# A change to a kernel

A Trainium2 kernel in raw Bass. Each change is traced through the code before it is run; then its result is given, and at the end why.

## The inputs

From the reference program:

~~~python
D_MODEL = 1024
BATCH = 1
SEQ = 256
DEPTH = 1
N_META = 16
BLOCK_Q = 128
EPS = 1e-6
MLA_HEADS = 8
MLA_Q_RANK = 256
MLA_KV_RANK = 256
MLA_NOPE_DIM = 64
MLA_ROPE_DIM = 32
MLA_V_DIM = 64
MLA_QK_DIM = MLA_NOPE_DIM + MLA_ROPE_DIM
ROPE_THETA = 10000.0
DIFF_HEADS = 4
DIFF_HEAD_DIM = 64
DIFF_V_DIM = 2 * DIFF_HEAD_DIM
DIFF_QK_WIDTH = DIFF_HEADS * 2 * DIFF_HEAD_DIM
DIFF_V_WIDTH = DIFF_HEADS * DIFF_V_DIM
NUM_BUCKETS = 32
MAX_DISTANCE = 128
_S1 = MLA_Q_RANK
_S2 = _S1 + MLA_KV_RANK
_S3 = _S2 + MLA_ROPE_DIM
_S4 = _S3 + DIFF_QK_WIDTH
_S5 = _S4 + DIFF_QK_WIDTH
IN_WIDTH = _S5 + DIFF_V_WIDTH
IN_SPLITS = (_S1, _S2, _S3, _S4, _S5)
MIX_WIDTH = MLA_HEADS * MLA_V_DIM + DIFF_V_WIDTH
PEER_HEADS = 8
PEER_N_KEYS = 128
PEER_N_EXPERTS = PEER_N_KEYS * PEER_N_KEYS
PEER_TOPK = 16
PEER_QUERY_DIM = 256
PEER_SUBKEY_DIM = PEER_QUERY_DIM // 2
PEER_CHUNK = 128
MEM_LEN = 256
HEAD_DIM = 64
CONV_CH = D_MODEL // 4
MOBA_WIDTH = D_MODEL // 2
GLA_WIDTH = D_MODEL // 4
def setup_inputs(seed=0):
    out = dict(first_inputs(seed))
    for name, value in second_inputs(seed + 1).items():
        if name != "x":
            out[name + "_2"] = value
    return out
def setup_inputs(seed=0):
    import zlib
    import numpy as np
    out = dict(_drawn_inputs(seed))
    spreads = {}
    factors = {'mla_q_norm': 5.27,
     'mla_kv_norm': 4.521,
     'mla_qk_norm_q': 5.222,
     'mla_qk_norm_k': 5.171,
     'sc_conv_b_2': 6.914,
     'gla_b_gate_2': 8.0,
     'gla_norm_g_2': 4.787,
     'norm_xattn_g_2': 8.0,
     'norm_mem_g_2': 8.0,
     'ffn_conv_b_2': 27.752,
     'norm_ffn_g_2': 8.0}
    for name, (base, spread) in spreads.items():
        noise = np.random.default_rng([zlib.crc32(name.encode()), seed]).standard_normal(out[name].shape)
        drawn = base * np.exp(spread * noise) if base else spread * noise
        out[name] = __import__('jax').numpy.asarray(drawn.astype(out[name].dtype))
    for name, factor in factors.items():
        out[name] = (out[name] * factor).astype(out[name].dtype)
    return out
~~~

## The kernel

This version passes the check below. Parts that the changes do not touch are left out, as marked.

~~~python
from contextlib import ExitStack
import math
import numpy as np
import concourse.bass as bass
from concourse import mybir
F32 = mybir.dt.float32
F32R = mybir.dt.float32r
BF16 = mybir.dt.bfloat16
U32 = mybir.dt.uint32
ALU = mybir.AluOpType
ACT = mybir.ActivationFunctionType
AX = mybir.AxisListType
P = 128
D = 1024
KT = D // P
NQ = 256
N_META = 16
NK = NQ + N_META
EPS = 1e-6
NEG = -1e30
RING = 4
LOADS_AHEAD = RING + 2
QK, NOPE, ROPE, HEADS = 96, 64, 32, 8
DH = 4
LAMBDA_INIT = 0.8 - 0.6 * math.exp(0.0)
BUCKETS, MAX_DIST = 32, 128
# ... lines 27 to 37 left out
B_IN = 0
# ... lines 39 to 60 left out
for _name, _n in (("ident", 128), ("iota", 128), ("blk64", 128), ("rot", QK), ("cos", NK), ("sin", NK),
                  ("mask", 2 * NK), ("bucket", LINE), ("rel", 2 * NQ), ("gmask", CHUNK), ("gblk", 256)):
# ... lines 63 to 73 stand in the diff
class At:
    def __init__(self, first, i=0, stride=0):
        self.first, self.i, self.stride = first, i, stride
    def plus(self, k):
        return At(self.first + k, self.i, self.stride)
    def mod(self, m):
        assert self.stride % m == 0
        return self.first % m
    def div(self, m):
        assert self.stride % m == 0
        return self.value(self.first // m, self.stride // m)
    def value(self, first=None, stride=None):
        first = self.first if first is None else first
        stride = self.stride if stride is None else stride
        return first + self.i * stride if stride else first
def build(nc, dram):
    ctx = ExitStack()
    with ctx:
# ... lines 92 to 94 left out
        def sem(name):
            if name not in sems:
                sems[name] = ctx.enter_context(nc.semaphore(name))
            return sems[name]
        raw = sb("raw", [P, RING, D])
        w_hi = sb("w_hi", [P, RING, D], F32R)
        w_lo = sb("w_lo", [P, RING, D], F32R)
# ... lines 102 to 104 left out
        kept = sb("kept", [P, N_CONSTS_KEPT])
        ones = sb("ones", [P, P])
        eps = sb("eps", [P, 8])
        kv_mem = sb("kv_mem", [P, RING, NQ])
        a_out = kv_mem
        route_t = sb("route_t", [P, 3, NQ])
# ... lines 111 to 116 stand in the diff
        def area(*shape, rows=P):
            size = int(np.prod(shape))
            a = big[0:rows, cursor[0]:cursor[0] + size]
            cursor[0] += size
            assert cursor[0] <= NKEYS * NQ, cursor[0]
# ... lines 122 to 125 left out
        sq = area(KT * NK)
        xf = area(KT * NK)
        rt = area(NK)
        rb = area(NK)
# ... lines 130 to 137 left out
        cst = area(N_CONSTS - N_CONSTS_KEPT)
        mem_t = res
        h_t = area(KT, NK)
        k_mem = kv_mem[:, 0:2, :]
        v_mem = kv_mem[:, 2:4, :]
        proj = area(9, NK)
        w_uq = area(2, HEADS * QK)
        w_ukv = area(2, HEADS * 128)
# ... lines 146 to 151 stand in the diff
        rope_a = acc_sb[0:QK, :].rearrange("p (h n) -> p h n", h=HEADS)
        scaled = work[:, :, :, :, :].rearrange("p a b c d -> p (a b c d)").bitcast(BF16)[:, 0:3072].rearrange(
            "p (g r a b) -> p g r a b", g=2, r=3, a=4)
        spare = work[:, :, :, :, :].rearrange("p a b c d -> p (a b c d)")
        v_mla = spare[:, 0:3 * 512].rearrange("p (t n) -> p t n", t=3)
# ... lines 157 to 163 left out
        head_of = area(HEADS * QK)
        map_of = area(2 * DH * 64)
        one_in = area(15)
        two_in = area(14)
        pair_in = area(14)
# ... lines 169 to 175 stand in the diff
        rope_sq = d_sq[NOPE:QK, DH * (NQ + NK):]
        bias = area(DH, 2, NK)
        rel_in = area(DH, rows=BUCKETS)
# ... lines 179 to 181 left out
        cursor[0] = common
# ... lines 183 to 199 left out
        cursor[0] = common
# ... lines 201 to 243 left out
        def pcol(name, k=0, rows=P):
            return par[0:rows, PARAMS[name][0] + k:PARAMS[name][0] + k + 1]
# ... lines 246 to 251 left out
        E_MODEL, E_QK, E_64, E_SUB, E_ONE = (eps[:, i:i + 1] for i in range(5))
# ... lines 253 to 256 left out
        def flat2(a):
            return a.rearrange("p a b -> p (a b)")
# ... lines 259 to 265 left out
        M_IN = 0
# ... lines 267 to 274 left out
        R_ATTN, R_MEM, R_PEER, R_MIX, R_XATTN, R_FFN, R_FINAL = range(7)
# ... lines 276 to 305 left out
        def key_tiles(u):
            at = 0
# ... lines 308 to 329 left out
            return sem(f"lo_{owner}"), n.value(before + 1, per)
        block = ctx.enter_context(nc.Block())
# ... lines 332 to 338 stand in the diff
            def next_load(n):
                if B_MEM <= n.first - RING < B_OUT:
                    sp.wait_ge(sem("block_used"), n.first - RING + 1)
                else:
                    sp.wait_ge(*rest_taken(n.plus(-RING)))
                load(n)
            def early(w):
                return (w // 2 if w % 2 else None) if w < 4 * PH else w - 2 * PH
            def store(c, m):
# ... lines 348 to 358 stand in the diff
            for k in range(B_BESIDE - B_EARLY):
                next_load(At(B_EARLY + LOADS_AHEAD + k))
                store(At(2 * PH + k), At(M_QUERY + 4 * PH + k + 1))
            with sp.Fori(0, EARLY_G // RING - 2) as i:
# ... lines 363 to 398 left out
        def _(pool):
            def lo(n):
                pool.wait_ge(sem("hi_done"), n.value(taken(n.first)))
# ... lines 402 to 404 left out
            def los(a, b):
                for n in range(a, b):
                    if lo_owner(n) == "pool":
                        lo(At(n))
            def norm_lo(r, T):
                for k in range(1, KT, 2):
                    pool.wait_ge(sem("rms_hi"), KT * (operands(r) - 1) + k + 1)
                    pool.tensor_tensor(x_k(1, k, T), xf[:, k * T:(k + 1) * T], x_k(0, k, T).bitcast(F32), ALU.subtract
                                       ).then_inc(sem("x_odd"), 1)
# ... lines 414 to 417 left out
                    pool.wait_ge(sem("rms_squares"), KT * r + k + 1)
# ... lines 419 to 424 left out
            def normalise(a, b):
                for u in range(a, b):
# ... lines 427 to 430 left out
                    for t in range(2):
                        s = scores_sb[:, u % 3, t, 0:seen(u, t)]
                        ins = pool.tensor_tensor(s, s, row_inv[:, u % 3, t:t + 1].to_broadcast([P, seen(u, t)]), ALU.mult)
                    ins.then_inc(sem("probs_normed"), 1)
            pool.memset(ones[:, :], 1.0).then_inc(sem("ones_set"), 1)
            for i, v in enumerate((EPS, QK * EPS, 64 * EPS, EPS / (1 - LAMBDA_INIT) ** 2, 1.0)):
                ins = pool.memset(eps[:, i:i + 1], v)
            ins.then_inc(sem("eps_set"), 1)
            pool.memset(one_in, 0.0)
            pool.memset(pair_in, 0.0)
# ... lines 441 to 452 stand in the diff
            pool.tensor_tensor(rope_a[:, :, 0:NQ], q_mla,
                               con("cos", QK, cst)[:, N_META:NK].unsqueeze(1).to_broadcast([QK, HEADS, NQ]),
                               ALU.mult).then_inc(sem("rope_cos"), 1)
            los(B_IN + 9, B_MEM)
            pool.wait_ge(sem("bias_loaded"), 16 * 2 * DH)
            pool.tensor_tensor(
                bias, bias, con("mask", at=cst).rearrange("p (t k) -> p t k", t=2).unsqueeze(1).to_broadcast([P, DH, 2, NK]),
                ALU.add).then_inc(sem("bias_ready"), 1)
# ... lines 461 to 486 left out
            pool.wait_ge(sem("x_odd"), KT // 2 * operands(R_XATTN))
# ... lines 488 to 492 left out
        def _(act):
# ... lines 494 to 497 left out
                    act.wait_ge(sem("block_used"), n.plus(1 - RING).value())
                act.activation(w_hi[:, s, :], raw[:, s, :], ACT.Copy).then_inc(sem("hi_done"), 1)
            ahead = [0]
            def his(upto):
                while ahead[0] < min(upto, N_BLOCKS):
                    if lo_owner(ahead[0]):
                        hi(At(ahead[0]))
                    ahead[0] += 1
            def evacuate(n, m, dst, rows=P, T=NQ, scale=1.0):
                act.wait_ge(sem("block_used"), n + 1)
                act.activation(dst, ps[0:rows, m % 2, 0:T], ACT.Copy, scale=scale).then_inc(sem("bank_free"), 1)
            def squares(src, k, T, n=1):
                act.activation(sq[:, k * T:(k + n) * T], src, ACT.Square).then_inc(sem("rms_squares"), n)
            def sqrt_table():
                act.activation(eps[:, 5:6], eps[:, 4:5], ACT.Sqrt)
# ... lines 513 to 544 stand in the diff
                    act.wait_ge(sem("line_stored"), 16 * h)
                act.activation(line[:, 0:LINE // 2], ps[:, 4, 0:LINE // 2], ACT.Copy)
                act.activation(line[:, LINE // 2:LINE], ps[:, 5, 0:LINE - LINE // 2], ACT.Copy).then_inc(sem("line_ready"), 1)
                act.wait_ge(sem("line_ready"), h + 1)
                act.dma_start(scratch[h, 0:P], line).then_inc(sem("line_stored"), 16)
            def evacuate_in(j):
                his(B_IN + j + 3)
                act.wait_ge(sem("block_used"), B_IN + j + 1)
                b = ps[:, (M_IN + j) % 2]
                if j == 4:
                    act.activation(rope_sq, b[NOPE:QK, 0:NK], ACT.Square)
                    ins = act.activation(rope_k, b[NOPE:QK, 0:NK], ACT.Copy, scale=pcol("qkk")[NOPE:QK])
                elif 5 <= j < 9:
                    act.activation(dq_sq[:, j - 5, :], b[:, N_META:NK], ACT.Square)
                    ins = act.activation(dqn[:, j - 5, :], b[:, N_META:NK], ACT.Copy, scale=pcol("dq"))
                elif 9 <= j < 13:
                    act.activation(dk_sq[:, j - 9, :], b[:, 0:NK], ACT.Square)
                    ins = act.activation(dkn[:, j - 9, :], b[:, 0:NK], ACT.Copy, scale=pcol("dk"))
                else:
                    ins = act.activation(proj[:, j if j < 4 else j - 8, :], b[:, 0:NK], ACT.Copy)
                ins.then_inc(sem("bank_free"), 1)
            def lat_squares(w):
                src, n = ((proj[:, 0:2, N_META:NK], NQ), (proj[:, 2:4, :], NK))[w]
                act.wait_ge(sem("bank_free"), M_IN + 2 * w + 2)
                act.activation(lat_sq[:, w * 2 * NQ:w * 2 * NQ + 2 * n].rearrange("p (a b) -> p a b", a=2), src,
                               ACT.Square).then_inc(sem("lat_squares"), 1)
# ... lines 571 to 578 stand in the diff
                act.activation(v_mla[0:rows, t, :], ps[0:rows, 2 + t % 2, :], ACT.Copy).then_inc(sem("v_ready"), 1)
            def k_out(w):
                act.wait_ge(sem("k_product"), w + 1)
                act.activation(sq[0:NOPE, 4 * w * NK:4 * (w + 1) * NK].rearrange("p (h n) -> p h n", h=4),
# ... lines 583 to 608 stand in the diff
            evacuate_in(6)
            act.wait_ge(sem("line_stored"), 16 * DH)
            for h in range(DH):
                for t in range(2):
# ... lines 613 to 618 stand in the diff
            evacuate_in(8)
            v_out(2)
            evacuate_in(9)
            k_out(0)
            evacuate_in(10)
# ... lines 624 to 626 left out
            act.activation(rk[0:8, 0, :], ps[0:8, 3, 0:NK], ACT.Sqrt, scale=1.0 / QK, bias=E_MODEL[0:8]).then_inc(sem("k_root"), 1)
            evacuate_in(12)
            act.wait_ge(sem("q_sum"), 1)
            for w, e in enumerate((E_QK, E_64)):
                at = q_sums + 16 * w
# ... lines 632 to 643 left out
                    act.wait_ge(sem("block_used"), B_MEM + j + 1)
# ... lines 645 to 652 left out
            def soft(u):
                act.wait_ge(sem("max_ready"), u + 1)
                kind, h = units[u]["kind"], units[u]["head"]
                for t in range(2):
# ... lines 657 to 659 left out
                    ins = act.activation(s, src, ACT.Exp, scale=rq[:, 0, t, h:h + 1] if kind == "mla" else 1.0,
                                         bias=row_max[:, u % 3, t:t + 1], accum_out=row_sum[:, u % 3, t:t + 1])
# ... lines 662 to 678 left out
                act.wait_ge(sem("block_used"), B_OUT2)
# ... lines 680 to 702 left out
            act.activation(sub_r, ps[0:8, 0, 0:NQ], ACT.Sqrt, scale=1.0 / (P * (1 - LAMBDA_INIT) ** 2),
                           bias=E_SUB[0:8]).then_inc(sem("sub_root"), 1)
# ... lines 705 to 711 left out
                act.wait_ge(sem("bank_free"), M_OUT + j + 1)
# ... lines 713 to 719 left out
                act.wait_ge(sem("block_used"), m.plus(B_QUERY - M_QUERY + 1).value())
                if c.first >= RING:
                    act.wait_ge(sem(f"early_stored{c.mod(RING)}"), c.div(RING) * 16)
                act.activation(a_out[:, c.mod(RING), :], ps[:, m.mod(2), 0:NQ], ACT.Gelu).then_inc(sem("bank_free"), 1)
# ... lines 724 to 752 left out
                act.wait_ge(sem("block_used"), d.value(B_PEER + max(2 * d.first, 1), 2 * d.stride))
# ... lines 754 to 768 left out
            act.wait_ge(sem("block_used"), B_IN2 - 3)
# ... lines 770 to 774 left out
            act.dma_start(cst2, dram["consts"][:, N_CONSTS_KEPT:]).then_inc(sem("cst2_loaded"), 16)
# ... lines 776 to 782 left out
            act.wait_ge(sem("block_used"), B_IN2 - 2)
# ... lines 784 to 802 left out
            for n in range(NCH):
                last = csum[:, CHUNK * n + CHUNK - 1:CHUNK * n + CHUNK]
                act.activation(e_end[:, CHUNK * n:CHUNK * n + CHUNK], csum[:, CHUNK * n:CHUNK * n + CHUNK], ACT.Exp,
                               scale=-1.0, bias=last)
# ... lines 807 to 809 left out
            act.wait_ge(sem("bank_free"), M_IN2 + 7)
# ... lines 811 to 832 left out
                act.wait_ge(sem("bank_free"), M_OUT2 + j + 1)
                squares(res[:, j, :], j, NQ)
            act.wait_ge(sem("block_used"), B_XQ)
# ... lines 836 to 843 left out
                act.wait_ge(sem("bank_free"), M_XO + b + 1)
# ... lines 845 to 850 left out
            def taps(p):
                for half, buf in enumerate((conv_a, conv_g)):
                    act.wait_ge(sem("bank_free"), p.value(M_FFN + 2 * p.first + half + 1, 2 * p.stride))
                    if half == 0 and p.first >= 2:
                        act.wait_ge(sem("act_used"), p.value(NKEYS + p.first - 1))
                    act.activation(buf[:, p.mod(2), :], up_out[:, half, p.mod(2), :], ACT.Identity, scale=pvar("cw", 6, 3 * half + 2, p),
                                   bias=pvar("cb", 2, half, p)).then_inc(sem("tap_done"), 1)
# ... lines 858 to 877 left out
            for f in range(2):
                at = slice(4 * f * NQ, 4 * (f + 1) * NQ)
                act.wait_ge(sem("rms_xf"), normed(R_FINAL) + 4 * f + 4)
# ... lines 881 to 883 left out
        def _(dve):
            steps = [0]
            def step(ins):
                steps[0] += 1
                ins.then_inc(sem("dve_step"), 1)
                dve.wait_ge(sem("dve_step"), steps[0])
            def lo(n):
                dve.wait_ge(sem("hi_done"), n.value(taken(n.first)))
# ... lines 892 to 895 left out
            def los(upto):
                while ahead[0] < min(upto, N_BLOCKS):
                    if lo_owner(ahead[0]) == "dve":
                        lo(At(ahead[0]))
                    ahead[0] += 1
            def norm(r, src, gain, T, operand=True):
                dve.wait_ge(sem("rms_root"), r + 1)
                step(dve.reciprocal(rb[:, 0:T], rt[:, 0:T]))
                def lower(k):
                    dve.wait_ge(sem("rms_hi"), KT * (operands(r) - 1) + k + 1)
                    dve.tensor_tensor(x_k(1, k, T), xf[:, k * T:(k + 1) * T], x_k(0, k, T).bitcast(F32), ALU.subtract
                                      ).then_inc(sem("x_even"), 1)
                for k in range(KT):
                    dve.scalar_tensor_tensor(out=xf[:, k * T:(k + 1) * T], in0=src[:, k, :], scalar=pcol(gain, k),
                                             in1=rb[:, 0:T], op0=ALU.mult, op1=ALU.mult).then_inc(sem("rms_xf"), 1)
                    if operand and k % 2:
                        lower(k - 1)
            def gained_lo(r, gain, tiles=range(KT)):
                for k in tiles:
                    dve.wait_ge(sem("rms_hi"), KT * (operands(r) - 1) + k + 1)
                    dve.scalar_tensor_tensor(out=x_k(1, k, NQ), in0=res[:, k, :], scalar=pcol(gain, k), in1=x_k(0, k, NQ).bitcast(F32),
                                             op0=ALU.mult, op1=ALU.subtract).then_inc(sem("x_odd" if k % 2 else "x_even"), 1)
            def inverse_root(r):
                dve.wait_ge(sem("rms_root"), r + 1)
                step(dve.reciprocal(rb[:, 0:NQ], rt[:, 0:NQ]))
# ... lines 921 to 926 stand in the diff
            l0 = PARAMS["lam"][0]
            dve.tensor_tensor(lam[0:64, 0:2], par[0:64, l0:l0 + 4:2], par[0:64, l0 + 1:l0 + 4:2], ALU.mult
                              ).then_inc(sem("lam_ready"), 1)
            dve.wait_ge(sem("windows_zero"), 1)
            dve.memset(one_in[:, 7:8], 1.0)
            dve.memset(pair_in[:, 6:8], 1.0)
            for a in range(2):
                ins = dve.memset(two_in[64 * a:64 * a + 64, 6 + a:7 + a], 1.0)
            ins.then_inc(sem("windows_set"), 1)
            dve.wait_ge(sem("kept_loaded"), 16)
# ... lines 937 to 952 stand in the diff
                    ins = dve.scalar_tensor_tensor(out=dst[:, k, :], in0=src[:, k, :], scalar=pcol(gain, k), in1=r,
                                                   op0=ALU.mult, op1=ALU.mult)
                ins.then_inc(sem("lat_ready"), 1)
            latent_norm(0)
# ... lines 957 to 962 stand in the diff
            dve.tensor_tensor(rope_kc, rope_k, con("cos", QK, cst)[NOPE:QK, :], ALU.mult).then_inc(sem("rope_kc_ready"), 1)
            los(B_IN + 10)
# ... lines 965 to 971 left out
            dve.tensor_tensor(q_mla, q_mla, rope_a[:, :, 0:NQ], ALU.add).then_inc(sem("q_ready"), 1)
# ... lines 973 to 984 left out
            def key_scale(w):
                at = slice(4 * w, 4 * w + 4)
# ... lines 987 to 1004 left out
            def soft_in(u):
# ... lines 1006 to 1024 left out
                if x["kind"] == "diff":
                    if u == U_DIFF:
                        dve.wait_ge(sem("bias_ready"), 1)
                    for t in range(2):
                        ins = dve.scalar_tensor_tensor(out=s[t], in0=src[t], scalar=rq[:, 1, t, 2 * h + x["map"]:2 * h + x["map"] + 1],
                                                       in1=bias[:, h, t, 0:seen(u, t)], op0=ALU.mult, op1=ALU.add)
                elif x["kind"] == "moba":
                    rel = con("rel", at=cst2).rearrange("p (t k) -> p t k", t=2)
                    for t in range(2):
                        ins = dve.scalar_tensor_tensor(out=s[t], in0=rel[:, t, 0:seen(u, t)], scalar=2.0 ** (-8.0 * (h + 1) / MH),
# ... lines 1035 to 1052 left out
            def combine(u):
                dve.wait_ge(sem("row_inverse"), u + 1)
                dve.wait_ge(sem("probs_normed"), u)
                for t in range(2):
                    n = seen(u, t)
                    s = scores_sb[:, u % 3, t, 0:n]
                    ins = dve.scalar_tensor_tensor(out=s, in0=s, scalar=row_inv[:, u % 3, t:t + 1], in1=scores_sb[:, (u - 1) % 3, t, 0:n],
# ... lines 1060 to 1117 left out
                dve.wait_ge(sem("block_used"), n + 1)
                dve.tensor_tensor(dst, ps[:, m % 2, 0:NQ], src, ALU.add).then_inc(sem("bank_free"), 1)
# ... lines 1120 to 1122 left out
            dve.wait_ge(sem("bank_free"), M_QUERY)
            norm(R_PEER, res, "ffn", NQ)
            def top16(src, rest_, vals, idx):
                for half in range(2):
                    at = slice(8 * half, 8 * half + 8)
# ... lines 1128 to 1137 left out
            for j in range(2 * PH):
# ... lines 1139 to 1141 left out
                if j % 2:
                    h = j // 2
                    dve.wait_ge(sem("key_scores_read"), j + 1)
                    for t in range(2):
                        ins = dve.tensor_tensor(cand[:, t, :].rearrange("p (a b) -> p a b", a=TOPK),
# ... lines 1147 to 1211 left out
                    dve.wait_ge(sem("block_used"), c.value(n, c.stride if c.first < EARLY else 2 * c.stride))
# ... lines 1213 to 1230 left out
                dve.wait_ge(sem("bank_free"), M_PEER - RING + 1 + c)
# ... lines 1232 to 1247 left out
            dve.wait_ge(sem("block_used"), B_IN2 - 3)
# ... lines 1249 to 1256 left out
                        dve.wait_ge(sem("block_used"), (B_IN2, N_BLOCKS)[r])
# ... lines 1258 to 1270 left out
                    dve.wait_ge(sem("block_used"), B_IN2 + k + 1)
                    dve.scalar_tensor_tensor(out=proj2[:, tile, :], in0=ps[:, (M_IN2 + k) % 2, 0:NQ],
                                             scalar=0.125 if 6 <= tile < 10 else 1.0, in1=rb[:, 0:NQ], op0=ALU.mult, op1=ALU.mult
                                             ).then_inc(sem("bank_free"), 1)
# ... lines 1275 to 1287 left out
            dve.wait_ge(sem("bank_free"), M_IN2 + 3)
# ... lines 1289 to 1300 left out
            for n in range(NCH - 1):
                dve.wait_ge(sem("gla_update"), n + 1)
                step(dve.tensor_tensor(upd[:, n, :], ps[:, 2 + n % 2, 0:256], con("gblk", at=cst2), ALU.mult))
                ins = dve.scalar_tensor_tensor(out=state[:, n + 1, :], in0=state[:, n, :], scalar=decay[:, n:n + 1],
# ... lines 1305 to 1324 left out
            dve.wait_ge(sem("bank_free"), M_IN2 + 17)
# ... lines 1326 to 1346 left out
            dve.wait_ge(sem("bank_free"), M_XQ)
# ... lines 1348 to 1351 left out
                dve.wait_ge(sem("block_used"), B_XQ + j + 1)
                dve.scalar_tensor_tensor(out=q_x[:, j, :], in0=ps[:, (M_XQ + j) % 2, 0:NQ], scalar=0.125, in1=rb[:, 0:NQ],
                                         op0=ALU.mult, op1=ALU.mult).then_inc(sem("bank_free"), 1)
# ... lines 1355 to 1358 left out
                dve.wait_ge(sem("block_used"), B_XO + b + 1)
                four = flat2(res[:, 4 * b:4 * b + 4, :])
                dve.tensor_tensor(four, banks(2 + 2 * b, 2), four, ALU.add).then_inc(sem("bank_free"), 1)
                los(B_FFN + 1)
                dve.wait_ge(sem("bank_free"), M_XO + b + 1)
# ... lines 1364 to 1366 left out
            def scale(p, half):
                done = B_FFN + 1 + half if p.first == 0 else B_FFN + 3 * p.first + half
                dve.wait_ge(sem("block_used"), p.value(done, 3 * p.stride))
                dve.tensor_tensor(up_out[:, half, p.mod(2), :], ps[:, half, 0:NQ], rb[:, 0:NQ], ALU.mult
                                  ).then_inc(sem("bank_free"), 1)
# ... lines 1372 to 1389 left out
                    dve.wait_ge(sem("block_used"), p.value(B_FFN + 3 * (p.first - 2) + 5, 3 * p.stride))
# ... lines 1391 to 1418 left out
        def _(pe):
            def parts(s, wa, wb, k_hi, k_lo):
                return ((w_hi[:, s, wa:wb], k_hi), (w_hi[:, s, wa:wb], k_lo), (w_lo[:, s, wa:wb], k_hi))
            def arrived(n):
                pe.wait_ge(*rest_taken(n))
            def project(n, m_bank, T=NQ, free=None, ready=None, tiles=range(KT), last=KT - 1):
                if 0 in tiles:
                    arrived(n)
                    if free is not None:
                        pe.wait_ge(*free)
                for k in tiles:
                    if ready is not None and ready(k) is not None:
                        pe.wait_ge(*ready(k))
                    for j, (w, x) in enumerate(parts(n.mod(RING), k * P, k * P + P, x_k(0, k, T), x_k(1, k, T))):
                        mm = pe.matmul(ps[:, m_bank, 0:T], w, x, start=(k == 0 and j == 0), stop=(k == last and j == 2))
                if last in tiles:
                    mm.then_inc(sem("block_used"), 1)
            def bank_free(m):
                return (sem("bank_free"), m - 1) if m >= 2 else None
# ... lines 1438 to 1441 left out
                pe.wait_ge(sem("rms_squares"), KT * r + k + 1)
                mm = pe.matmul(ps[:, bank, 0:T], ones[:, :], sq[:, k * T:(k + 1) * T], start=(k == 0), stop=(k == KT - 1))
                if k == KT - 1:
                    mm.then_inc(sem("rms_sum"), 1)
            def norm(r, T, bank=2):
                for k in range(KT):
                    norm_sum(r, k, T, bank)
            def operand(r):
                return lambda k: (sem("x_odd" if k % 2 else "x_even"), KT // 2 * (operands(r) - 1) + k // 2 + 1)
            def mixed(n, m, r, begun):
# ... lines 1452 to 1454 left out
                pe.wait_ge(sem("rms_squares"), KT * (r + 1))
                pe.matmul(ps[:, 2, 0:NQ], ones[:, :], sq[:, (KT - 1) * NQ:KT * NQ], start=False, stop=True
                          ).then_inc(sem("rms_sum"), 1)
# ... lines 1458 to 1461 left out
                return mm
            def keep_warm(n, bank):
# ... lines 1464 to 1474 stand in the diff
                for a, e, b in ((0, LINE // 2, 4), (LINE // 2, LINE, 5)):
                    mm = pe.matmul(ps[:, b, 0:e - a], rel_rep[:, h, :], con("bucket", BUCKETS, cst)[:, a:e], start=True, stop=True)
                mm.then_inc(sem("line_done"), 1)
            def latent_sum(w):
                n = (NQ, NK)[w]
# ... lines 1480 to 1487 stand in the diff
                    pe.wait_ge(sem("v_ready"), 1)
                for k in range(2):
                    mm = pe.matmul(ps[0:rows, 2 + t % 2, :], ckvn[:, k, P * t:P * t + rows], w_ukv[:, k, 512:1024],
                                   start=(k == 0), stop=(k == 1))
                mm.then_inc(sem("v_product"), 1)
            def keys(w):
                for h in range(4):
                    for k in range(2):
                        a = NOPE * (4 * w + h)
                        mm = pe.matmul(ps[0:NOPE, 4 + h, 0:NK], w_ukv[:, k, a:a + NOPE], ckvn[:, k, :], start=(k == 0), stop=(k == 1))
                mm.then_inc(sem("k_product"), 1)
            def key_spread(w):
                for h in range(4):
# ... lines 1501 to 1521 stand in the diff
            for h in range(HEADS):
                for k in range(2):
                    mm = pe.matmul(ps[0:QK, 4 + h // 2, (h % 2) * NQ:(h % 2 + 1) * NQ], w_uq[:, k, QK * h:QK * h + QK],
# ... lines 1525 to 1531 stand in the diff
            project_in(7)
            pe.wait_ge(sem("q_squares"), 1)
            spread(4, con("rot", QK, cst), flat2(q_mla), HEADS * NQ, QK).then_inc(sem("qk_turned"), 1)
            project_in(8)
# ... lines 1536 to 1552 left out
            for k in range(KT):
                project_in(12, range(k, k + 1))
                for t in range(2):
                    at = q_sums + 8 * t + k
                    pe.matmul(ps[:, 7, at:at + 1], xf[0:QK, k * NQ + P * t:k * NQ + P * t + P], ones[0:QK, 0:1], start=True, stop=True)
            for k in range(KT):
                project_in(13, range(k, k + 1))
                t, h = k // DH, k % DH
                at = q_sums + 16 + 8 * t + 2 * h
# ... lines 1562 to 1568 left out
            pe.wait_ge(sem("bank_free"), M_IN + 13)
# ... lines 1570 to 1593 left out
                        pe.wait_ge(sem("rms_xf"), KT * (R_MEM + 1))
# ... lines 1595 to 1600 left out
                        mm.then_inc(sem("block_used"), 1)
# ... lines 1602 to 1696 left out
            pe.wait_ge(sem("bank_free"), M_OUT)
# ... lines 1698 to 1720 left out
                    project(At(B_OUT + j), (M_OUT + j) % 2, NQ, (sem("bank_free"), M_OUT), heads_out if j == 0 else None, half)
# ... lines 1722 to 1726 left out
                pe.wait_ge(sem("bank_free"), M_QUERY + 2 * j + 1)
# ... lines 1728 to 1759 left out
                    project(At(B_BESIDE + j, i, RING), m.mod(2), NQ, (sem("bank_free"), m.plus(-1).value()))
# ... lines 1761 to 1772 left out
                mm.then_inc(sem("block_used"), 1)
# ... lines 1774 to 1781 left out
                mm.then_inc(sem("block_used"), 1)
            def turn_sums():
                for k in range(KT):
                    for t in range(2):
                        at = (k % 2) * NQ + P * t
# ... lines 1787 to 1810 left out
            pe.wait_ge(sem("bank_free"), M_PEER)
# ... lines 1812 to 1827 left out
            pe.wait_ge(sem("bank_free"), M_IN2 + 1)
# ... lines 1829 to 1832 left out
            pe.wait_ge(sem("bank_free"), M_IN2 + 5)
# ... lines 1834 to 1876 left out
            pe.wait_ge(sem("bank_free"), M_IN2 + 11)
# ... lines 1878 to 1884 left out
            pe.wait_ge(sem("bank_free"), M_IN2 + 19)
# ... lines 1886 to 1889 left out
            pe.wait_ge(sem("bank_free"), M_OUT2)
# ... lines 1891 to 1901 left out
            pe.wait_ge(sem("bank_free"), M_XQ + 1)
# ... lines 1903 to 1906 left out
            pe.wait_ge(sem("bank_free"), M_XO)
# ... lines 1908 to 1917 left out
                    mm.then_inc(sem("block_used"), 1)
# ... lines 1919 to 1928 left out
                    free = (sem("bank_free"), p.value(M_FFN + 2 * p.first - 1 + half, 2 * p.stride)) if p.first else None
# ... lines 1930 to 1987 left out
def layout(a):
    def lay(name):
        return np.asarray(a[name], np.float32)
    def tiles(w):
# ... lines 1992 to 2012 left out
    at = 0
# ... lines 2014 to 2060 left out
def kernel(**inputs):
# ... lines 2062 to 2065 left out
    dram = {name: nc.dram_tensor(name, a.shape, F32, kind="ExternalInput").ap() for name, a in arrays.items()}
    dram["out"] = nc.dram_tensor("out", (P, KT * NQ), F32, kind="ExternalOutput").ap()
# ... lines 2068 to 2070 left out
~~~

## The check

Each version is built for the chip and then run in the instruction-level simulator with its race detector on. The run must end, and the outputs must be finite and agree with the reference within bounds. A version can fail by a data race, a semaphore race, a deadlock, NaN or inf, wrong values, a read of memory that it has not written, or a refusal by the build. The simulator fills memory that was never written with NaN and refuses most reads of bytes that still belong to an earlier tile. The race detector takes semaphore waits and drains, with what follows from them, as order. Queue order serves between TensorE's matmuls and transposes, except in the row-tile case below; on another engine it does not order a compute instruction's write after an earlier compute instruction's read, whatever the distance. It also counts as data races, when nothing orders them, two engines on one PSUM bank and 32-partition quadrant, reads included; two matmuls from different row tiles of one tiling mode into one bank and quadrant; and two Pool instructions in which different Q7 cores both read or both write the same 16 partitions, the cores being counted from each operand's start partition. A wait on an engine's compute instruction covers its earlier compute instructions. Most reads of SBUF or PSUM bytes last written under another tensor's name are refused, padding included.

## Change 1, to the kernel above

~~~diff
--- before.py
+++ after.py
@@ -63,11 +63,15 @@
     CONSTS[_name] = (sum(n for _, n in CONSTS.values()), _n)
 N_CONSTS = sum(n for _, n in CONSTS.values())
 N_CONSTS_KEPT = 2 * 128
+Q_FULL = 21682
+UNDIVIDED_IN = 4
 def taken(n):
     return n + 1 if n < B_MEM else n + 1 - (B_OUT - B_MEM)
 def lo_owner(n):
     if B_MEM <= n < B_OUT:
         return None
+    if n == 0:
+        return "dve"
     if B_QUERY <= n < B_V + 2:
         return "pool"
     return "pool" if n % 2 == 0 else "dve"
@@ -111,6 +115,9 @@
         marks = route_t[:, :, :].rearrange("p a b -> p (a b)").bitcast(BF16).rearrange("p (m a b) -> p m a b", m=3, a=4)
         work = sb("work", [P, 2, 2, 4, P])
         h_op = sb("h_op", [P, 2, 2, NQ], F32R)
+        with nc.sbuf_tensor("before_q_full", [P, Q_FULL], F32):
+            with nc.sbuf_tensor("in_op", [P, 2, KT, NK], F32R) as in_op:
+                pass
         big = sb("big", [P, NKEYS * NQ])
         ps = ctx.enter_context(nc.psum_tensor("ps", [P, 8, 512], F32))
         cursor = [0]
@@ -146,6 +153,7 @@
         latent = area(2 * NQ + 2 * NK)
         cqn = latent[:, 0:2 * NQ].rearrange("p (a b) -> p a b", a=2)
         ckvn = latent[:, 2 * NQ:].rearrange("p (a b) -> p a b", a=2)
+        assert cursor[0] == Q_FULL
         q_full = area(HEADS, NQ)
         k_full = area(HEADS, NK)
         q_mla, k_mla = q_full[0:QK], k_full[0:QK]
@@ -169,7 +177,10 @@
         rq = area(2, 2, 8)
         rk = area(2, NK)
         mem_rt, mem_rb = acc_sb[:, 0:NQ], acc_sb[:, NQ:2 * NQ]
-        lat_sq = xf[:, 0:2 * NQ + 2 * NK]
+        lat_sq = spare[:, 0:2 * NQ + 2 * NK]
+        kept_mem = kv_mem[:, :, :].rearrange("p a b -> p (a b)")
+        lat_r = (kept_mem[:, 0:NQ], kept_mem[:, NQ:NQ + NK])
+        eps_r2 = kept_mem[:, NQ + NK:NQ + 2 * NK]
         d_sq = big[:, sq_begin:sq_begin + DH * (NQ + NK) + NK]
         dq_sq = d_sq[:, 0:DH * NQ].rearrange("p (a b) -> p a b", a=DH)
         dk_sq = d_sq[:, DH * NQ:DH * (NQ + NK)].rearrange("p (a b) -> p a b", a=DH)
@@ -332,7 +343,10 @@
         @block.sync
         def _(sp):
             sp.dma_start(par[:, :], dram["params"]).then_inc(sem("par_loaded"), 16)
-            sp.wait_ge(sem("h_loaded2"), 16)
+            for c in range(2, 4):
+                at = slice(2 * c * NK, 2 * (c + 1) * NK)
+                sp.dma_start(flat2(h_t)[:, at], dram["h_t"][:, at]).then_inc(sem(f"h_loaded{c}"), 16)
+            sp.wait_ge(sem("h_loaded0"), 16)
             def load(n):
                 sp.dma_start(raw[:, n.mod(RING), :], dram["blocks"][bass.ds(n.value(), 1)].rearrange("a p c -> p (a c)")
                              ).then_inc(sem(f"raw_loaded{n.mod(RING)}"), 16)
@@ -348,11 +362,22 @@
                 sp.wait_ge(sem("bank_free"), m.value())
                 sp.dma_start(early_store[bass.ds(c.value(), 1)].rearrange("a p t -> p (a t)"), a_out[:, c.mod(RING), :]
                              ).then_inc(sem(f"early_stored{c.mod(RING)}"), 16)
-            for j in range(RING):
-                load(At(j))
-            sp.dma_start(flat2(mem_t[:, :, :]), dram["mem_t"]).then_inc(sem("mem_loaded"), 16)
+            load(At(0))
+            sp.wait_ge(sem("h_loaded3"), 16)
+            load(At(1))
+            sp.dma_start(kept[:, :], dram["consts"][:, 0:N_CONSTS_KEPT]).then_inc(sem("kept_loaded"), 16)
+            sp.dma_start(rel_in, dram["rel_bias"]).then_inc(sem("rel_loaded"), 16)
+            load(At(2))
+            sp.dma_start(cst, dram["consts"][:, N_CONSTS_KEPT:]).then_inc(sem("cst_loaded"), 16)
+            load(At(3))
             for n in range(RING, B_EARLY + LOADS_AHEAD):
                 next_load(At(n))
+                if n == RING:
+                    sp.dma_start(flat2(w_uq), dram["w_uq"]).then_inc(sem("wu_loaded"), 16)
+                if n == RING + 1:
+                    sp.dma_start(flat2(w_ukv), dram["w_ukv"]).then_inc(sem("wu_loaded"), 16)
+                if n == RING + 2:
+                    sp.dma_start(flat2(mem_t[:, :, :]), dram["mem_t"]).then_inc(sem("mem_loaded"), 16)
                 w = n - LOADS_AHEAD - B_QUERY
                 if w >= 0 and early(w) is not None:
                     store(At(early(w)), At(M_QUERY + w + 1))
@@ -441,12 +466,13 @@
             pool.memset(head_of, 0.0)
             pool.memset(map_of, 0.0)
             pool.memset(flat2(rk), 0.0)
-            pool.memset(flat2(q_full), 0.0)
-            pool.memset(flat2(k_full), 0.0)
             pool.memset(two_in, 0.0).then_inc(sem("windows_zero"), 1)
-            los(B_IN, B_IN + 1)
+            los(B_IN, B_IN + 5)
             norm_lo(R_ATTN, NK)
-            los(B_IN + 1, B_IN + 9)
+            los(B_IN + 5, B_IN + 9)
+            pool.wait_ge(sem("block_used"), UNDIVIDED_IN)
+            pool.memset(flat2(q_full)[QK:P], 0.0)
+            pool.memset(flat2(k_full)[QK:P], 0.0)
             pool.wait_ge(sem("cst_loaded"), 16)
             pool.wait_ge(sem("rms_xf"), KT * (R_MEM + 1))
             pool.wait_ge(sem("q_raw"), 1)
@@ -513,32 +539,30 @@
             def root(r, T, bank=2):
                 act.wait_ge(sem("rms_sum"), r + 1)
                 act.activation(rt[:, 0:T], ps[:, bank, 0:T], ACT.Sqrt, scale=1.0 / D, bias=E_MODEL).then_inc(sem("rms_root"), 1)
-            def norm_hi(r, T, n):
+            def norm_hi(r, T, n, tiles=range(KT)):
                 if n:
                     act.wait_ge(sem("block_used"), n)
-                for k in range(KT):
+                for k in tiles:
                     act.wait_ge(sem("rms_xf"), normed(r) + k + 1)
                     act.activation(x_k(0, k, T), xf[:, k * T:(k + 1) * T], ACT.Copy).then_inc(sem("rms_hi"), 1)
             def gained_hi(r, gain, tiles):
                 for k in tiles:
                     act.activation(x_k(0, k, NQ), res[:, k, :], ACT.Copy, scale=pcol(gain, k)).then_inc(sem("rms_hi"), 1)
-            for c in range(4):
+            for c in range(2):
                 at = slice(2 * c * NK, 2 * (c + 1) * NK)
                 act.dma_start(flat2(h_t)[:, at], dram["h_t"][:, at]).then_inc(sem(f"h_loaded{c}"), 16)
-            act.dma_start(kept[:, :], dram["consts"][:, 0:N_CONSTS_KEPT]).then_inc(sem("kept_loaded"), 16)
-            act.dma_start(rel_in, dram["rel_bias"]).then_inc(sem("rel_loaded"), 16)
             act.wait_ge(sem("eps_set"), 1)
             sqrt_table()
             act.wait_ge(sem("par_loaded"), 16)
             for c in range(4):
                 act.wait_ge(sem(f"h_loaded{c}"), 16)
+                for k in range(2 * c, 2 * c + 2):
+                    act.activation(in_op[:, 0, k, :], h_t[:, k, :], ACT.Copy, scale=pcol("attn", k)).then_inc(sem("in_hi"), 1)
+                if c == 1:
+                    his(1)
+            his(2)
+            for c in range(4):
                 squares(flat2(h_t)[:, 2 * c * NK:2 * (c + 1) * NK], 2 * c, NK, 2)
-            root(R_ATTN, NK)
-            his(2)
-            act.dma_start(cst, dram["consts"][:, N_CONSTS_KEPT:]).then_inc(sem("cst_loaded"), 16)
-            act.dma_start(flat2(w_uq), dram["w_uq"]).then_inc(sem("wu_loaded"), 16)
-            act.dma_start(flat2(w_ukv), dram["w_ukv"]).then_inc(sem("wu_loaded"), 16)
-            norm_hi(R_ATTN, NK, 0)
             def line_out(h):
                 act.wait_ge(sem("line_done"), h + 1)
                 if h:
@@ -571,8 +595,7 @@
             def lat_root(w):
                 n = (NQ, NK)[w]
                 act.wait_ge(sem("lat_sum"), w + 1)
-                act.activation((rt, rb)[w][:, 0:n], ps[:, 2 + w, 0:n], ACT.Sqrt, scale=1.0 / 256,
-                               bias=E_MODEL).then_inc(sem("lat_root"), 1)
+                act.activation(lat_r[w], ps[:, 2 + w, 0:n], ACT.Sqrt, scale=1.0 / 256).then_inc(sem("lat_root"), 1)
             def v_out(t):
                 rows = min(P, NK - P * t)
                 act.wait_ge(sem("v_product"), t + 1)
@@ -583,26 +606,28 @@
                                ps[0:NOPE, 4:8, 0:NK], ACT.Square)
                 act.activation(k_mla[0:NOPE, 4 * w:4 * w + 4, :], ps[0:NOPE, 4:8, 0:NK], ACT.Copy,
                                scale=pcol("qkk")[0:NOPE]).then_inc(sem("k_raw"), 1)
+            evacuate_in(0)
+            evacuate_in(1)
+            his(B_IN + 5)
+            lat_squares(0)
+            root(R_ATTN, NK)
+            act.activation(eps_r2, rt, ACT.Square, scale=math.sqrt(2 * EPS)).then_inc(sem("eps_r2"), 1)
+            norm_hi(R_ATTN, NK, 0, range(0, 3))
+            evacuate_in(2)
+            norm_hi(R_ATTN, NK, 0, range(3, 6))
+            lat_root(0)
+            evacuate_in(3)
+            lat_squares(1)
+            norm_hi(R_ATTN, NK, 0, range(6, 8))
+            line_out(0)
+            line_out(1)
+            evacuate_in(4)
+            lat_root(1)
+            line_out(2)
+            line_out(3)
+            evacuate_in(5)
             act.wait_ge(sem("mem_loaded"), 16)
             squares(flat2(mem_t[:, :, :]), 0, NQ, KT)
-            act.wait_ge(sem("x_even"), KT // 2)
-            act.wait_ge(sem("x_odd"), KT // 2)
-            evacuate_in(0)
-            line_out(0)
-            evacuate_in(1)
-            lat_squares(0)
-            line_out(1)
-            act.wait_ge(sem("rms_sum"), R_MEM + 1)
-            act.activation(mem_rt, ps[:, 3, 0:NQ], ACT.Sqrt, scale=1.0 / D, bias=E_MODEL).then_inc(sem("rms_root"), 1)
-            evacuate_in(2)
-            lat_root(0)
-            line_out(2)
-            evacuate_in(3)
-            lat_squares(1)
-            line_out(3)
-            evacuate_in(4)
-            lat_root(1)
-            evacuate_in(5)
             act.wait_ge(sem("q_product"), 1)
             act.activation(flat2(q_mla), banks(4, 4)[0:QK, :], ACT.Copy, scale=pcol("qkq", rows=QK)).then_inc(sem("q_raw"), 1)
             act.activation(xf[0:QK, 0:HEADS * NQ], banks(4, 4)[0:QK, :], ACT.Square).then_inc(sem("q_squares"), 1)
@@ -613,6 +638,8 @@
                     start = FAR - N_META - P * t
                     src = skewed[h, start:start + P * (LINE - 1)].rearrange("(p j) -> p j", j=LINE - 1)[:, 0:NK]
                     act.dma_start(bias[:, h, t, :], src).then_inc(sem("bias_loaded"), 16)
+            act.wait_ge(sem("rms_sum"), R_MEM + 1)
+            act.activation(mem_rt, ps[:, 3, 0:NQ], ACT.Sqrt, scale=1.0 / D, bias=E_MODEL).then_inc(sem("rms_root"), 1)
             evacuate_in(7)
             v_out(0)
             v_out(1)
@@ -921,6 +948,17 @@
             dve.wait_ge(sem("par_loaded"), 16)
             for c in range(4):
                 dve.wait_ge(sem(f"h_loaded{c}"), 16)
+                for k in range(2 * c, 2 * c + 2):
+                    dve.wait_ge(sem("in_hi"), k + 1)
+                    dve.scalar_tensor_tensor(out=in_op[:, 1, k, :], in0=h_t[:, k, :], scalar=pcol("attn", k),
+                                             in1=in_op[:, 0, k, :].bitcast(F32), op0=ALU.mult, op1=ALU.subtract).then_inc(sem("in_lo"), 1)
+                if c == 2:
+                    los(1)
+            los(2)
+            dve.wait_ge(sem("rms_squares"), KT)
+            step(dve.tensor_tensor(sq[:, 0:4 * NK], sq[:, 0:4 * NK], sq[:, 4 * NK:8 * NK], ALU.add))
+            dve.tensor_tensor(sq[:, 0:2 * NK], sq[:, 0:2 * NK], sq[:, 2 * NK:4 * NK], ALU.add).then_inc(sem("squares_folded"), 1)
+            los(4)
             norm(R_ATTN, h_t, "attn", NK)
             dve.wait_ge(sem("rel_loaded"), 16)
             dve.tensor_copy(rel_rep, rel_in.unsqueeze(2).to_broadcast([BUCKETS, DH, P])).then_inc(sem("rel_ready"), 1)
@@ -937,16 +975,9 @@
             for a, n in ((head_of, QK), (map_of, 64)):
                 ins = dve.tensor_copy(a[0:8].rearrange("p (h n) -> p h n", h=8), ident[0:8, 0:8].unsqueeze(2).to_broadcast([8, 8, n]))
             ins.then_inc(sem("heads_set"), 1)
-            los(B_IN + 4)
-            dve.wait_ge(sem("rms_root"), R_MEM + 1)
-            step(dve.reciprocal(mem_rb, mem_rt))
-            for k in range(KT):
-                ins = dve.scalar_tensor_tensor(out=mem_t[:, k, :], in0=mem_t[:, k, :], scalar=pcol("mem", k), in1=mem_rb,
-                                               op0=ALU.mult, op1=ALU.mult)
-            ins.then_inc(sem("rms_xf"), KT)
             def latent_norm(w):
                 src, dst, n, gain = ((proj[:, 0:2, N_META:NK], cqn, NQ, "qn"), (proj[:, 2:4, :], ckvn, NK, "kvn"))[w]
-                r = (rt, rb)[w][:, 0:n]
+                r = lat_r[w]
                 dve.wait_ge(sem("lat_root"), w + 1)
                 step(dve.reciprocal(r, r))
                 for k in range(2):
@@ -957,6 +988,12 @@
             los(B_IN + 6)
             latent_norm(1)
             los(B_IN + 8)
+            dve.wait_ge(sem("rms_root"), R_MEM + 1)
+            step(dve.reciprocal(mem_rb, mem_rt))
+            for k in range(KT):
+                ins = dve.scalar_tensor_tensor(out=mem_t[:, k, :], in0=mem_t[:, k, :], scalar=pcol("mem", k), in1=mem_rb,
+                                               op0=ALU.mult, op1=ALU.mult)
+            ins.then_inc(sem("rms_xf"), KT)
             dve.wait_ge(sem("bank_free"), M_IN + 5)
             dve.wait_ge(sem("cst_loaded"), 16)
             dve.wait_ge(sem("q_product"), 1)
@@ -1464,11 +1501,29 @@
                 for _ in range(n):
                     pe.matmul(ps[:, bank, 0:P], ones[:, :], ones[:, :], start=True, stop=True)
             pe.wait_ge(sem("ones_set"), 1)
-            norm(R_ATTN, NK)
-            keep_warm(20, 5)
+            keep_warm(34, 5)
             def project_in(j, tiles=range(KT)):
                 n, m = B_IN + j, M_IN + j
-                project(At(n), m % 2, NK, bank_free(m), operand(R_ATTN) if j == 0 else None, tiles)
+                project(At(n), m % 2, NK, bank_free(m), operand(R_ATTN) if j == UNDIVIDED_IN else None, tiles)
+            def undivided_in(j):
+                n, m = At(B_IN + j), M_IN + j
+                if j == 0:
+                    pe.wait_ge(sem("hi_done"), 1)
+                else:
+                    arrived(n)
+                if bank_free(m) is not None:
+                    pe.wait_ge(*bank_free(m))
+                out, s = ps[:, m % 2, 0:NK], n.mod(RING)
+                for k in range(KT):
+                    if j == 0:
+                        pe.wait_ge(sem("in_lo"), k + 1)
+                    for part in range(2):
+                        pe.matmul(out, w_hi[:, s, k * P:k * P + P], in_op[:, part, k, :], start=(k == 0 and part == 0), stop=False)
+                if j == 0:
+                    arrived(n)
+                for k in range(KT):
+                    mm = pe.matmul(out, w_lo[:, s, k * P:k * P + P], in_op[:, 0, k, :], start=False, stop=(k == KT - 1))
+                mm.then_inc(sem("block_used"), 1)
             def relative_line(h):
                 if h:
                     pe.wait_ge(sem("line_ready"), h)
@@ -1480,8 +1535,9 @@
                 pe.wait_ge(sem("lat_squares"), w + 1)
                 for k in range(2):
                     a = w * 2 * NQ + k * n
-                    mm = pe.matmul(ps[:, 2 + w, 0:n], ones[:, :], lat_sq[:, a:a + n], start=(k == 0), stop=(k == 1))
-                mm.then_inc(sem("lat_sum"), 1)
+                    pe.matmul(ps[:, 2 + w, 0:n], ones[:, :], lat_sq[:, a:a + n], start=(k == 0), stop=False)
+                pe.wait_ge(sem("eps_r2"), 1)
+                pe.matmul(ps[:, 2 + w, 0:n], ones[:, :], eps_r2[:, NK - n:NK], start=False, stop=True).then_inc(sem("lat_sum"), 1)
             def values(t):
                 rows = min(P, NK - P * t)
                 if t == 2:
@@ -1501,21 +1557,23 @@
                     a = QK * (4 * w + h)
                     mm = pe.matmul(ps[0:QK, 4 + h, 0:NK], head_of[:, a:a + QK], rk[:, 0, :], start=True, stop=True)
                 mm.then_inc(sem("k_spread"), 1)
-            project_in(0)
+            undivided_in(0)
+            undivided_in(1)
+            pe.wait_ge(sem("squares_folded"), 1)
+            for k in range(2):
+                mm = pe.matmul(ps[:, 2, 0:NK], ones[:, :], sq[:, k * NK:(k + 1) * NK], start=(k == 0), stop=(k == 1))
+            mm.then_inc(sem("rms_sum"), 1)
+            undivided_in(2)
+            latent_sum(0)
+            undivided_in(3)
             pe.wait_ge(sem("rel_ready"), 1)
             pe.wait_ge(sem("cst_loaded"), 16)
             relative_line(0)
-            project_in(1)
+            project_in(4)
             relative_line(1)
-            norm(R_MEM, NQ, bank=3)
-            project_in(2)
+            latent_sum(1)
             relative_line(2)
-            latent_sum(0)
-            project_in(3)
             relative_line(3)
-            project_in(4)
-            pe.wait_ge(sem("rms_root"), R_MEM + 1)
-            latent_sum(1)
             pe.wait_ge(sem("wu_loaded"), 32)
             pe.wait_ge(sem("lat_ready"), 1)
             pe.wait_ge(sem("line_ready"), DH)
@@ -1525,7 +1583,10 @@
                                    cqn[:, k, :], start=(k == 0), stop=(k == 1))
             mm.then_inc(sem("q_product"), 1)
             project_in(5)
+            pe.wait_ge(sem("lat_root"), 2)
+            norm(R_MEM, NQ, bank=3)
             project_in(6)
+            pe.wait_ge(sem("rms_root"), R_MEM + 1)
             pe.wait_ge(sem("lat_ready"), 2)
             values(0)
             values(1)
~~~

### Trace

1. The diff, hunk by hunk.
- Constants: `Q_FULL`, `UNDIVIDED_IN = 4`; block 0's low part moves to DVE.
- Allocation: `in_op`, 2 x 8 x 272 = 4352 F32R columns, placed then released at about the address of `big` column 21682.
- `lat_sq` moves to `spare` (`work`); `lat_r` and `eps_r2` live in `kv_mem`.
- SP: takes `h_loaded2/3`, kept, rel, cst, `w_uq`, `w_ukv` and a later mem_t load.
- Pool: los(0,5) before `norm_lo`; memsets of q_full/k_full shrink to rows 96:128, after `block_used` >= 4.
- ACT: `in_hi`, new order of evacuations, `root`, `norm_hi`, `lat_root`; mem root later.
- DVE: `in_lo`, fold of `sq`, `los` moved, memory norm later.
- PE: 34 warm matmuls on bank 5, `undivided_in(0..3)` on banks 0/1, folded sum on bank 2, `latent_sum` on banks 2/3 with a third matmul, R_MEM norm on bank 3 later.

2. Does the start deadlock? ACT issues `in_hi` 1..8 with `his(1)` after c == 1. DVE follows with `in_lo` 1..8, and `los(1)` after c == 2 waits for `hi_done` 1, already issued. PE `undivided_in(0)` waits for `hi_done` 1, `in_lo` 1..8, then `arrived(0)`. ACT `evacuate_in(0)` first calls `his(3)`, then waits for `block_used` 1. `undivided_in(1)` needs lo(1), given by DVE `los(2)` after `hi_done` 2. The start moves.

3. The fold. DVE waits for `rms_squares` >= 8, adds columns 4NK..8NK onto 0..4NK through `step`, then 2NK..4NK onto 0..2NK with `squares_folded`. PE sums two blocks of NK and raises `rms_sum` to 1. All 8 tiles are counted. The later `squares(mem_t)` write over `sq` follows `evacuate_in(5)`, which waits for `block_used` 6, so PE's reads are over; PE's wait on `squares_folded` also puts DVE's reads before it.

4. Middle section, deadlock again. DVE `los(4)` needs `hi_done` 4: `evacuate_in(1)` calls `his(4)` before its own wait. `norm(R_ATTN)` waits for `rms_root`, which ACT gives after `lat_squares(0)`. `norm_hi` runs in pieces 0..2, 3..5, 6..7; between them ACT waits for `block_used` 3 and 4 and `lat_sum` 1. PE's `undivided_in(2)` needs `lo(2)` (Pool, `hi_done` 3) and `bank_free` 1; `latent_sum(0)` needs `lat_squares` 1 and `eps_r2` 1; `undivided_in(3)` needs lo(3) and `bank_free` 2. None needs a later `norm_hi`. Then `rel_ready` follows the DVE norm, `relative_line(0)` precedes `project_in(4)`, and `line_out(0)` follows `norm_hi(6..7)`. No cycle appears in the printed lines.

5. The latent arithmetic. `eps_r2` = (sqrt(2 EPS) rt)^2 = 2 EPS rt^2. Summed by `ones` over 128 partitions it gives 256 EPS rt^2, and scale 1/256 yields mean square + EPS rt^2, which is the correct epsilon for a latent left undivided by rt. For w = 0, `eps_r2[:, 16:272]` matches the query columns. The values hold.

6. `in_op` over `big`. It covers almost all of q_full (2048), all of k_full (2176), and about 128 columns more. The area that follows k_full may be declared in lines left out, so its first writer cannot be named here. For q_full and k_full: Pool's memsets wait for `block_used` 4, after PE's last `in_op` read, and PE's `in_lo` waits put the ACT and DVE writes before that. Rows 0:96 of q_mla are written by ACT after `q_product`, later on the same PE stream. The zero rows reach the score matmuls through Pool's later `rope_cos`; the DVE add that reads `rope_a` precedes `q_ready`, though the wait between them lies in left-out lines.

7. Bank 2. Its first users in turn are:
- PE: the folded sum, `mm = pe.matmul(ps[:, 2, 0:NK], ones[:, :], sq[...]` with `rms_sum` on the last.
- ACT: `root(R_ATTN, NK)`, reading `ps[:, 2, 0:NK]` after `rms_sum` 1.
- PE: `latent_sum(0)`, writing `ps[:, 2 + w, 0:n]` = bank 2, columns 0:256, with start on k == 0.

What puts the third after the second? PE's waits after `rms_sum` are, in order: `arrived(2)`; `bank_free(2)` = `bank_free` >= 1; `lat_squares` >= 1; and only after the two latent matmuls `pe.wait_ge(sem("eps_r2"), 1)`.

8. Each wait is followed to its source.
- `bank_free` >= 1 comes from `evacuate_in(0)`, first in ACT's list.
- `arrived(2)` is Pool's low part of block 2, which waits for `hi_done` 3; `hi(2)` is issued by `his(3)` inside `evacuate_in(0)`. In Pool's program `los(B_IN, B_IN + 5)` stands before `norm_lo`, so nothing from `rms_hi` enters.
- `lat_squares` >= 1 comes from `lat_squares(0)`, which ACT issues directly before `root(R_ATTN, NK)`. It covers `evacuate_in(0)`, `evacuate_in(1)` and the squares, not the root.

An increment on an earlier ACT instruction says nothing about a later one. `eps_r2` is the first signal that follows the root's read, and it orders only the third matmul, when the two with start and accumulation have already been allowed to write.

9. Was this order given before? Formerly `project_in(0)` waited for `operand(R_ATTN)`, that is `x_even`/`x_odd`, produced after `rb`, which follows `rms_root`. The undivided projections drop exactly those waits, and `operand` now appears first in `project_in(4)`, after `latent_sum(0)`. The order was lost with the move.

10. Can time save it? `undivided_in(2)` has 24 matmuls between the sum and the latent write, so in practice the root may well have read. That is distance, not order. The Trainium skill's PSUM page says TensorE writing and ScalarE reading one bank and quadrant at once raises a collision, and tells kernels to guard by bank and quadrant with semaphores. The overlap here is also of the same bytes.

11. Bank 3, for comparison. `lat_root(1)` reads it, and `norm(R_MEM, NQ, bank=3)` follows `pe.wait_ge(sem("lat_root"), 2)`; `values` follows `rms_root` 2. `latent_sum(1)` is bank 3's first use. That bank is guarded; only bank 2's first turnover is not.

12. Remaining. `lat_sq` in `spare`: `v_out(0)` overwrites `v_mla` after `v_product`, later than both latent sums on PE. `lat_r[1]` (columns 256:528) and `eps_r2` (528:800) are disjoint. Bank 5 warm matmuls precede `relative_line` on PE alone.

13. Weighing. Deadlock and wrong values find no support. The unordered pair in steps 7 and 8, ACT's root read of bank 2 against PE's first `latent_sum(0)` write, exists on every schedule and is met early. The forecast is a data race on PSUM bank 2.

Verdict before the run: it fails with a data race (chance of passing: 8 in 100).

### Result

The version failed with a data race.

~~~text
RaceCondition: Single-core race (core 0)
READ(big) without proper synchronization with prior op WRITE(big) which is Activation instruction #24, but this READ is only synchronized with Activation instructions through #21.
Prior Instruction I-900 : ACT Activation wait:S[rms_sum]>=1 out=[dt.float32@big_set+4352:[[32768, 128], [1, 272]]] in=[dt.float32@ps_set+1024:[[4096, 128], [1, 272]], dt.float32@eps_set:[[8, 128], [1, 1]], 0.0009765625, 0] func=ActivationFunctionType.Sqrt  update:S[rms_root]++1
Current Instruction I-901 : ACT Activation out=[dt.float32@kv_mem_set+528:[[1024, 128], [1, 272]]] in=[dt.float32@big_set+4352:[[32768, 128], [1, 272]], 0, 0.001414213562373095, 0] func=ActivationFunctionType.Square  update:S[eps_r2]++1
~~~

## Trying a fix

The message names Activation's own read after write. I-900 is `root(R_ATTN, NK)`: it reads bank 2 and writes `rt`, `big` columns 4352 on, then raises `rms_root`. I-901, the change's new `eps_r2` line, reads those 272 columns with no wait. Its order reaches only through Activation instruction #21, while the write is #24; queue order does not serve on this engine. The repair can supply a wait for `rms_root` at `R_ATTN + 1` between the two, because `root` already raises it. Steps 7 and 8 found a second unordered pair: `latent_sum(0)` starts writing bank 2 before any wait covers the root's read. Moving the existing `eps_r2` wait above both matmuls closes it, since that later Activation instruction covers the root.

~~~diff
--- before.py
+++ after.py
@@ -612,4 +612,5 @@
             lat_squares(0)
             root(R_ATTN, NK)
+            act.wait_ge(sem("rms_root"), R_ATTN + 1)
             act.activation(eps_r2, rt, ACT.Square, scale=math.sqrt(2 * EPS)).then_inc(sem("eps_r2"), 1)
             norm_hi(R_ATTN, NK, 0, range(0, 3))
@@ -1534,8 +1535,8 @@
                 n = (NQ, NK)[w]
                 pe.wait_ge(sem("lat_squares"), w + 1)
+                pe.wait_ge(sem("eps_r2"), 1)
                 for k in range(2):
                     a = w * 2 * NQ + k * n
                     pe.matmul(ps[:, 2 + w, 0:n], ones[:, :], lat_sq[:, a:a + n], start=(k == 0), stop=False)
-                pe.wait_ge(sem("eps_r2"), 1)
                 pe.matmul(ps[:, 2 + w, 0:n], ones[:, :], eps_r2[:, NK - n:NK], start=False, stop=True).then_inc(sem("lat_sum"), 1)
             def values(t):
~~~

`rms_root` reaches 1 only from the root's write, so the square is ordered after it. `eps_r2` needs `rms_sum` 1, which TensorE raised before `undivided_in(2)`, so the earlier wait closes no cycle. Counts, memory and arithmetic stay as they are. The remaining risk is a fault that this one hid, above all `in_op` reaching about 128 columns past `k_full` and users of moved buffers in left-out lines. Passing is more likely than not. Chance of passing: 77 in 100.

The patched version failed with a data race.

~~~text
RaceCondition: Serialization hazard (Pool instruction with Q7 core 6 writing SBUF partitions 96-111 then Pool instruction with Q7 core 0 writing SBUF partitions 96-111): the earlier instruction is Pool instruction #25 and engine Pool is only synchronized with Pool instructions through #23 when the current instruction issues; two Q7 cores both reading, or both writing, the same 16 SBUF partitions at the same time can corrupt data and hang the Pool engine (seen on trn2 hardware). Make the Pool engine wait for the earlier instruction's completion before it issues the current one.
Earlier instruction:
I-610 :  PL TensorTensor wait:S[hi_done]>=9 out=[dt.float32r@w_lo_set:[[4096, 128], [1, 1024]]] in=[dt.float32@raw_set:[[4096, 128], [1, 1024]], dt.float32@w_hi_set:[[4096, 128], [1, 1024]]] op=AluOpType.subtract  update:S[lo_pool]++1
Current instruction:
[cut]
~~~

### A second try, on top of the first

Both reported races are gone, and a fault that they hid now shows, in a hunk that the trace passed. I-610 waits for `hi_done` 9, so it is Pool's `lo` of block 8: 128 partitions from 0, with core 6 on 96-111. The current instruction is cut; a core 0 write there fits the change's `pool.memset(flat2(q_full)[QK:P], 0.0)`, because cores are counted from start partition 96. `block_used` 4 does not cover block 8's `lo`. A full-row memset would need ordering against other engines' rows, so waits are the repair. Pool must wait for `rest_taken` of block 8. The same slip stands behind the memsets: the next 128-partition `lo`, in `los(B_IN + 9, B_MEM)`, meets them with core 6, so their completion needs a wait as well.

~~~diff
--- before.py
+++ after.py
@@ -472,6 +472,8 @@
             los(B_IN + 5, B_IN + 9)
             pool.wait_ge(sem("block_used"), UNDIVIDED_IN)
+            pool.wait_ge(*rest_taken(At(B_IN + 8)))
             pool.memset(flat2(q_full)[QK:P], 0.0)
-            pool.memset(flat2(k_full)[QK:P], 0.0)
+            pool.memset(flat2(k_full)[QK:P], 0.0).then_inc(sem("pad_zero"), 1)
+            pool.wait_ge(sem("pad_zero"), 1)
             pool.wait_ge(sem("cst_loaded"), 16)
             pool.wait_ge(sem("rms_xf"), KT * (R_MEM + 1))
~~~

Block 8's `lo` has already been issued when Pool waits for it, and `pad_zero` follows the second memset, whose wait covers the first; neither wait can close a cycle. The two memsets use the same cores on the same partitions, and the rope product stays on partitions 0-95. The repair adds one semaphore. What remains is a further hidden fault, likeliest where `in_op` runs about 128 columns past `k_full` or in left-out lines, so passing is likely but not certain. Chance of passing: 72 in 100.

The patched version passed the check.

The pass confirms the patches together; the patched version was not run on a chip. They cure both reported faults, and no run tested the bank 2 move or the `pad_zero` wait alone. "Both reported races are gone" is wrong: one race had been reported, and bank 2's pair never was. The moved `eps_r2` wait also orders the first two latent matmuls after ACT's square, which bank 2 alone does not need. The second message is cut before its current instruction, so the `q_full` memset is inferred from the cores and partitions that it names. Most of `rest_taken` lies in left-out lines; that it gives `lo_pool` for block 8 fits the update in I-610.

## Why change 1 failed

The deciding rule is the checker's: outside TensorE, queue order does not order a read after an earlier write; only waits and drains count. Before the change, the printed readers of `rt` after a root were on DVE, behind `rms_root` or `lat_root`.

The second fault has its own rule. Two Pool instructions in which different Q7 cores both read or both write the same 16 partitions need an order from a wait or a drain between them, and the cores are counted from each operand's start partition. The old memsets covered all rows from partition 0, so their cores matched those of the full-height `lo` instructions. The slice `[QK:P]` moved the start to 96 and shifted the count.

For the chip, the Trainium skill's Vector page reports stale same-engine reads, among them a ScalarE accumulator output used as the next op's `scale`. The pair here is a plain ScalarE tensor written and read back, so harm from it on a chip is inferred, likely but not settled. The two-core hazard is real on trn2.

The trace in hindsight. The forecast of a data race was right, its place wrong. Step 5 checked the arithmetic of `eps_r2` and never asked what orders `rt` before it. The bank 2 gap of steps 7 and 8 is real by the printed waits, but no run reported it, and the patched version closes it. Step 8 is false in calling `eps_r2` "the first signal that follows the root's read": the root itself raises `rms_root`; `eps_r2` is the first that PE waits for. Step 13's "is met early" did not make that pair the first one reported. Step 6 ordered Pool's memsets against the users of `in_op` but not against Pool's own `lo` instructions, and never counted cores from partition 96; that was the second fault. The columns past `k_full` that it left open brought no failure in the passing run.

To carry over. When a change adds an instruction that reads what an earlier instruction on the same engine wrote, and the engine is not TensorE, look for a wait or a drain between the two that covers the write, whatever their distance. When it moves the start partition of a Pool operand, recount the Q7 cores against the Pool instructions before and after it.
